# A change to a kernel

A Trainium2 kernel in Tile for eight cores. Each change is traced through the code before it is run; then its result is given, and at the end why.

## The inputs

From the reference program:

~~~python
D_MODEL = 2048
BATCH = 1
SEQ = 256
DEPTH = 1
HEAD_DIM = 64
SWA_HEADS = 16
SWA_KV_HEADS = 2
SWA_WINDOW = 128
DSA_HEADS = 8
DSA_KV_RANK = 128
IDX_HEADS = 8
IDX_DIM = 64
DSA_TOPK_MAX = 256
QBLOCK = 128
RET_HEADS = 8
RET_CHUNK = 128
A_WIDTH = SWA_HEADS * HEAD_DIM
B_WIDTH = DSA_HEADS * HEAD_DIM
C_WIDTH = RET_HEADS * HEAD_DIM
MIX_WIDTH = A_WIDTH + B_WIDTH + C_WIDTH
MIX_COLS = (
    A_WIDTH, SWA_KV_HEADS * HEAD_DIM, SWA_KV_HEADS * HEAD_DIM,
    B_WIDTH, DSA_KV_RANK, IDX_HEADS * IDX_DIM, IDX_DIM, IDX_HEADS,
    C_WIDTH, C_WIDTH, C_WIDTH, C_WIDTH,
)
MIX_IN_WIDTH = sum(MIX_COLS)
MIX_SPLITS = [int(v) for v in np.cumsum(MIX_COLS)[:-1]]
D_FF = 5504
N_MOD = 9
EPS = 1e-6
kernel_name = "hymba_style_swa_dsa_retention_macaron"
_drawn_inputs = setup_float32
def setup_float32(seed: int = 0) -> dict:
    key = jax.random.key(0)
    ks = jax.random.split(key, 17)
    f32 = jnp.float32
    nrm = lambda k, shp, sc: jax.random.normal(k, shp, f32) * sc
    return {
        "x": nrm(ks[0], (BATCH, SEQ, D_MODEL), 1.0),
        "c": nrm(ks[1], (BATCH, D_MODEL), 1.0),
        "ada_w": nrm(ks[2], (DEPTH, D_MODEL, N_MOD * D_MODEL), 0.5 * D_MODEL ** -0.5),
        "ada_b": nrm(ks[3], (DEPTH, N_MOD * D_MODEL), 0.01),
        "norm_g": 1.0 + nrm(ks[4], (DEPTH, 6, D_MODEL), 0.05),
        "ffn1_w_in": nrm(ks[5], (DEPTH, D_MODEL, 2 * D_FF), D_MODEL ** -0.5),
        "ffn1_w_out": nrm(ks[6], (DEPTH, D_FF, D_MODEL), D_FF ** -0.5),
        "ffn2_w_in": nrm(ks[7], (DEPTH, D_MODEL, 2 * D_FF), D_MODEL ** -0.5),
        "ffn2_w_out": nrm(ks[8], (DEPTH, D_FF, D_MODEL), D_FF ** -0.5),
        "mix_w_in": nrm(ks[9], (DEPTH, D_MODEL, MIX_IN_WIDTH), D_MODEL ** -0.5),
        "mix_w_out": nrm(ks[10], (DEPTH, MIX_WIDTH, D_MODEL), MIX_WIDTH ** -0.5),
        "swa_sinks": nrm(ks[11], (DEPTH, SWA_HEADS), 1.0),
        "dsa_kv_norm": 1.0 + nrm(ks[12], (DEPTH, DSA_KV_RANK), 0.05),
        "dsa_w_uk": nrm(ks[13], (DEPTH, DSA_KV_RANK, DSA_HEADS, HEAD_DIM), DSA_KV_RANK ** -0.5),
        "dsa_w_uv": nrm(ks[14], (DEPTH, DSA_KV_RANK, DSA_HEADS, HEAD_DIM), DSA_KV_RANK ** -0.5),
        "ret_norm": 1.0 + nrm(ks[15], (DEPTH, C_WIDTH), 0.05),
    }
def setup_float32(seed=0):
    import zlib
    import numpy as np
    out = dict(_drawn_inputs(seed))
    spreads = {}
    factors = {}
    for name, (base, spread) in spreads.items():
        noise = np.random.default_rng([zlib.crc32(name.encode()), seed]).standard_normal(out[name].shape)
        drawn = base * np.exp(spread * noise) if base else spread * noise
        out[name] = __import__('jax').numpy.asarray(drawn.astype(out[name].dtype))
    for name, factor in factors.items():
        out[name] = (out[name] * factor).astype(out[name].dtype)
    return out
def setup_inputs():
    return {k: jnp.asarray(v).astype(jnp.bfloat16) for k, v in setup_float32(0).items()}
~~~

## The kernel

This version passes the check below. Parts that the changes do not touch are left out, as marked.

~~~python
import math
import numpy as np
import concourse.bass as bass
from concourse import mybir
dt = mybir.dt
Alu = mybir.AluOpType
Act = mybir.ActivationFunctionType
AX = mybir.AxisListType
BF = dt.bfloat16
F32 = dt.float32
MESH = ("core_a", "core_b", "hbm")
NEG = -1.0e30
EPS = 1e-6
FF = 688
WN = 704 + 688
def input_shard_spec():
    return {
        "x": (None, MESH, None),
        "c": (None, MESH),
        "ada_w": (None, MESH, None),
        "ffn1_w_out": (None, MESH, None),
        "ffn2_w_out": (None, MESH, None),
        "swa_sinks": (None, MESH),
        "ret_norm": (None, MESH),
    }
# ... lines 26 to 42 left out
def kernel(tc, ins, outs):
    nc = tc.nc
    SYNC = mybir.DependencyInfo(mybir.DependencyClass.Sync, mybir.DependencyReason.DATA)
# ... lines 46 to 54 left out
    with es:
        cst = es.enter_context(tc.sbuf_pool(name="cst", bufs=1))
        wp = es.enter_context(tc.sbuf_pool(name="wp", bufs=1))
        tp = es.enter_context(tc.sbuf_pool(name="tp", bufs=1))
        pp = es.enter_context(tc.psum_pool(name="pp", bufs=8))
        def ps(name, dtype=F32):
            return pp.tile([128, 512 if dtype == F32 else 1024], dtype, name=name, tag="ps")
        def C(shape, dtype, name):
            return cst.tile(shape, dtype, name=name)
        def T(shape, dtype, name, bufs=1, tag=None):
            return tp.tile(shape, dtype, name=name, tag=tag or name, bufs=bufs)
        E = mybir.EngineType
# ... lines 67 to 70 left out
        idn = C([128, 128], BF, "idn")
# ... lines 72 to 90 left out
        BUDGET = [3.8]
        def load(out, in_, run=512):
            n = 1
            for d in in_.shape:
                n *= d
            us = n * 2 / 330e3 * (1 if run >= 512 else 2)
            i = nc.sync.dma_start(out=out, in_=in_)
            tot, j = us, len(loads) - 1
            while j >= 0 and tot + loads[j][1] <= BUDGET[0]:
                tot += loads[j][1]
                j -= 1
            if j >= 0:
                tc.add_manual_dep(i.ins, loads[j][0].ins.name, SYNC, reason="pace")
            if hold:
                tc.add_manual_dep(i.ins, hold.pop().ins.name, SYNC, reason="leave the queue to an exchange")
            loads.append((i, us))
            return i
        ada_v = ins["ada_w"][0].rearrange("(k p) n -> p k n", p=128)
        wa = [None] * 9
        def load_ada(n):
            w = wp.tile([128, 2, 2048], BF, name="wa", tag="wa", bufs=3)
            for k in range(2):
                for h in range(2):
                    load(w[:, k, 1024 * h:1024 * h + 1024], ada_v[:, k, 2048 * n + 1024 * h:2048 * n + 1024 * h + 1024])
            wa[n] = w
        def load_win(name, qs=range(8)):
            v = ins[name][0].rearrange("(k p) n -> p k n", p=128)
            out = []
            for q in qs:
                w = wp.tile([128, 2848], BF, name="wi", tag="wi", bufs=8)
                wv = w[:, 0:2 * WN].rearrange("p (k n) -> p k n", k=2)
                load(wv[:, :, 0:704], v[:, 2 * q:2 * q + 2, bass.ds(pid * FF, 704)])
                load(wv[:, :, 704:WN], v[:, 2 * q:2 * q + 2, bass.ds(pid * FF + 5504, FF)])
                out += [wv[:, 0], wv[:, 1]]
            return out
        def load_wout(name):
            v = ins[name][0]
            out = []
            for k in range(6):
                w = wp.tile([128, 2048], BF, name="wo", tag="wo", bufs=6)
# ... lines 131 to 139 left out
        wa[0], wa[1] = [wp.tile([128, 2, 2048], BF, name="wa", tag="wa", bufs=3) for _ in range(2)]
        def load_ada_half(h):
            for n in range(2):
                for k in range(2):
                    load(wa[n][:, k, 1024 * h:1024 * h + 1024],
                         ada_v[:, k, 2048 * n + 1024 * h:2048 * n + 1024 * h + 1024])
        load_ada_half(0)
        pid = nc.sync.partition_id()
# ... lines 148 to 164 left out
        def allgather(dst, src):
            s = cc.sems[next(semi)]
            inc = cc.remote_dma_broadcast_einops(dst, src, remote_sem=s, repeat="R p f -> S p R f")
            cc.wait_inc(s, inc, acquire=[dst])
        def alltoall(dst, src):
            s = cc.sems[next(semi)]
            inc = cc.remote_dma_broadcast_einops(dst, src, remote_sem=s, rearrange="R p S f -> S p R f")
            cc.wait_inc(s, inc, acquire=[dst])
# ... lines 173 to 179 left out
        pt = ps("ptx", BF)
        for k in range(16):
            nc.tensor.transpose(pt[:, 32 * k:32 * k + 32], xo[:, 128 * k:128 * k + 128], idn[0:32, 0:32])
        nc.vector.tensor_copy(xT[:].rearrange("p a t -> p (a t)"), pt[:, 0:512])
        def rstd_of(src_ps, n, scale, name):
            l = T([128, n], F32, name + "_l", tag="rs_l%d" % n, bufs=2)
            r = T([128, n], F32, name + "_r", tag="rs_r%d" % n, bufs=2)
            nc.scalar.activation(l[:], src_ps, Act.Ln, bias=epsc[:], scale=scale)
            nc.scalar.activation(r[:], l[:], Act.Exp, scale=-0.5)
            return r
        def token_rstd(src, name):
            sq = T([128, 16, 32], BF, "sq", bufs=2)
            nc.scalar.activation(sq[:].rearrange("p a b -> p (a b)"), src, Act.Square)
            p_ = ps("pst")
            for k in range(16):
                nc.tensor.matmul(p_[:, 0:32], ones[:], sq[:, k, :], start=(k == 0), stop=(k == 15))
            return rstd_of(p_[:, 0:32], 32, 1.0 / 2048, name)
        def bc_t(r):
            return r[:].unsqueeze(1).to_broadcast([128, 16, 32])
        def bc_k(v):
            return v.unsqueeze(2).to_broadcast([128, 16, 32])
# ... lines 201 to 213 left out
        nc.scalar.preload_act_table(Act.Silu)
        def mod_group(i, parts):
            n = 16 * len(parts)
            p_ = ps("pmod")
            for j, part in enumerate(parts):
                for t in range(16):
                    for k in range(2):
                        nc.tensor.matmul(p_[:, 16 * j + t:16 * j + t + 1], wa[part][:, k, 128 * t:128 * t + 128],
                                         cond[:, k:k + 1], start=(k == 0), stop=(k == 1))
            mp = C([128, n], F32, "mp%d" % i)
            nc.vector.tensor_copy(mp[:], p_[:, 0:n])
            allgather(md[i][:], mp[:])
        def mod_sum(i, parts):
            n = 16 * len(parts)
            m = C([128, n], F32, "mod%d" % i)
            nc.vector.tensor_reduce(m[:], md[i][:].rearrange("p r c -> p c r"), AX.X, Alu.add)
            nc.vector.tensor_tensor(m[:], m[:], adab[:, 16 * parts[0]:16 * parts[0] + n], Alu.add)
            return [m[:, 16 * j:16 * j + 16] for j in range(len(parts))]
        def warm(n):
            if n:
                w_ = ps("pwarm")
                for _ in range(n):
                    nc.tensor.matmul(w_[:, 0:512], idn[:], wrm[:], start=True, stop=True)
        def pre_vec(sc, i, name):
            v = C([128, 16], F32, name)
            nc.vector.scalar_tensor_tensor(v[:], sc, 1.0, gains[:, 16 * i:16 * i + 16], Alu.add, Alu.mult)
            return v[:]
        def post_vec(gt, i, w, name):
            v = C([128, 16], F32, name)
            nc.vector.scalar_tensor_tensor(v[:], gt, w, gains[:, 16 * i:16 * i + 16], Alu.mult, Alu.mult)
            return v[:]
        def mod0(h):
            p_ = ps("pmod")
            for j in range(2):
                for t in range(8):
                    for k in range(2):
                        c = 1024 * h + 128 * t
                        nc.tensor.matmul(p_[:, 8 * j + t:8 * j + t + 1], wa[j][:, k, c:c + 128], cond[:, k:k + 1],
                                         start=(k == 0), stop=(k == 1))
            mp = C([128, 16], F32, "mp0%d" % h)
            nc.vector.tensor_copy(mp[:], p_[:, 0:16])
            allgather(md0[h][:], mp[:])
        def scale0(h):
            m = C([128, 2, 8], F32, "mod0%d" % h)
            nc.vector.tensor_reduce(m[:].rearrange("p j t -> p (j t)"), md0[h][:].rearrange("p r c -> p c r"),
                                    AX.X, Alu.add)
            nc.vector.tensor_tensor(m[:], m[:], adab[:, 0:32].rearrange("p (j t) -> p j t", j=2)[:, :, 8 * h:8 * h + 8],
                                    Alu.add)
            a1 = C([128, 8], F32, "A1%d" % h)
            nc.vector.scalar_tensor_tensor(a1[:], m[:, 1], 1.0, gains[:, 8 * h:8 * h + 8], Alu.add, Alu.mult)
            for k in range(8):
                v = agA[:, :, 256 * h + 32 * k:256 * h + 32 * k + 32]
                nc.vector.tensor_scalar(v, v, a1[:, k:k + 1], m[:, 0, k:k + 1], Alu.mult, Alu.add)
        mod0(0)
        allgather(agA[:, :, 256:512], n1[:, 8:16].rearrange("p a b -> p (a b)"))
        pt = ps("ptr", BF)
# ... lines 270 to 272 left out
        gains = C([128, 128], F32, "gains")
# ... lines 274 to 305 left out
        Rt = C([128, 256], F32, "Rt")
# ... lines 307 to 313 left out
        ocT = C([128, 256], BF, "ocT")
        nc.gpsimd.memset(ocT[64:128, :], 0.0)
        c80 = C([128, 1], F32, "c80")
        nc.vector.memset(c80[:], 80.0)
        kvg = gains[:, 98:99]
        kvg8 = C([128, 1], F32, "kvg8")
        nc.vector.tensor_scalar(kvg8[:], kvg, 0.125, None, Alu.mult)
        idf = C([128, 128], F32, "idf")
        nc.vector.tensor_copy(idf[:], idn[:])
        def hk(ag, k):
            return ag[:, :, 32 * k:32 * k + 32]
        def ffn(ag, win, wout, mid=None, pre_out=None, early=None):
            pg = [ps("pg%d" % i) for i in range(6)]
            def mm(k, i):
                m = min(128, WN - 128 * i)
                nc.tensor.matmul(pg[i // 2][0:m, 256 * (i % 2):256 * (i % 2) + 256],
                                 win[k][:, 128 * i:128 * i + m], hk(ag, k),
                                 start=(k == 0 and i % 2 == 0), stop=(k == 15), skip_group_check=True)
            for k in range(12):
                if k == 4 and early:
                    early()
                for i in range(11):
                    mm(k, i)
            for lo, hi in ((0, 2), (2, 4), (4, 6), (6, 8), (8, 11)):
                for k in range(12, 16):
                    for i in range(lo, hi):
                        mm(k, i)
            sg = T([128, 6, 256], BF, "sg")
            act = act0
            def fl(t):
                return t.rearrange("p a b -> p (a b)")
            for b in range(3):
                nc.scalar.activation(fl(sg[64:128, 2 * b:2 * b + 2]), pg[b][0:64, :], Act.Silu)
                n = 512 if b < 2 else 256
                nc.scalar.activation(fl(sg[0:64, 2 * b + 1:2 * b + 1 + n // 256]), pg[b][64:128, 0:n], Act.Silu)
            nc.scalar.preload_act_table_set("natural_log_exp_and_others")
            nc.vector.tensor_tensor(act[64:128, 0, :], sg[64:128, 0, :], pg[2][64:128, 256:512], Alu.mult)
# ... lines 351 to 369 left out
            py = ps("py")
# ... lines 371 to 373 left out
        def evict_out(a2s, c, h, po):
            o = a2s[:, c].rearrange("p s j t -> p j s t")[:, 2 * h:2 * h + 2]
            i_ = po[:].rearrange("p (j s t) -> p j s t", j=2, s=8)
            if h == 0:
                nc.vector.tensor_copy(o, i_)
            else:
                nc.scalar.copy(o, i_)
        def send(c):
            alltoall(a2d[:, c], a2s[:, c].rearrange("p s j t -> p s (j t)"))
        def sum8(c, py, first=True):
            for r in range(8):
                nc.tensor.matmul(py[:, 128 * c:128 * c + 128], idn[:], a2d[:, c, r, :],
                                 start=(first and r == 0), stop=(r == 7), skip_group_check=True)
        def post(py, Gv, name):
            ry = token_rstd(py[:], name)
            u = T([128, 16, 32], F32, "u")
            nc.vector.tensor_tensor(u[:], py[:].rearrange("p (k t) -> p k t", k=16), bc_k(Gv), Alu.mult)
            nc.vector.tensor_tensor(u[:], u[:], bc_t(ry), Alu.mult)
            nc.vector.tensor_tensor(xT[:], xT[:], u[:], Alu.add)
        def pre(Av, sh, ag, name, silu=False):
            rx = token_rstd(xflat, name)
            u = T([128, 16, 32], F32, "u2", tag="u")
            nc.vector.tensor_tensor(u[:], xT[:], bc_k(Av), Alu.mult)
            h = T([128, 16, 32], BF, "hown", bufs=2)
            for lo in (0, 8):
                hs = slice(lo, lo + 8)
                nc.vector.tensor_tensor(u[:, hs], u[:, hs], rx[:].unsqueeze(1).to_broadcast([128, 8, 32]), Alu.mult)
                nc.vector.tensor_tensor(h[:, hs], u[:, hs], sh[:, hs].unsqueeze(2).to_broadcast([128, 8, 32]), Alu.add)
                allgather(ag[:, :, 32 * lo:32 * lo + 256], h[:, hs].rearrange("p a b -> p (a b)"))
            if silu:
                nc.scalar.preload_act_table(Act.Silu)
            return h
        def second_half():
            mod0(1)
            scale0(1)
        py1 = ffn(hT1, win1, wout1, mid=lambda: mod_group(1, [2, 3, 4]), early=second_half)
        gt1, sh2, sc2 = mod_sum(1, [2, 3, 4])
        G1 = post_vec(gt1, 1, 0.5, "G1")
        A2 = pre_vec(sc2, 2, "A2")
        mv = ins["mix_w_in"][0].rearrange("(k p) n -> p k n", p=128)
        wz, wzv = [], []
        for q in range(4):
            w = wp.tile([128, 2848], BF, name="wi", tag="wi", bufs=8)
            wv = w[:].rearrange("p (k n) -> p k n", k=4)
            for h in (0, 2):
                load(wv[:, h:h + 2, 0:712], mv[:, 4 * q + h:4 * q + h + 2, 1792:2504])
            wz += [wv[:, i] for i in range(4)]
            wzv.append(wv)
        wqk = C([128, 16, 128], BF, "wqk")
        wkb, waq, wga, wvv = [wp.tile([128, 2848], BF, name="wi", tag="wi", bufs=8)[:, 0:2048].rearrange(
            "p (k n) -> p k n", k=16) for _ in range(4)]
        def strip(w, lo, n, col):
            st = 512 // n
            for k in range(0, 16, st):
                load(w[:, k:k + st, lo:lo + n], mv[:, k:k + st, bass.ds(col, n)], run=2 * n)
        BUDGET[0] = 2.8
        strip(wkb, 64, 64, pid * 64 + 1280)
        for q in range(4):
            nc.gpsimd.tensor_copy(wkb[:, 4 * q:4 * q + 4, 0:64], wzv[q][:, :, 640:704])
        strip(waq, 0, 128, pid * 128)
        strip(wga, 0, 64, pid * 64 + 4040)
        strip(wga, 64, 64, (pid >> 2) * 64 + 1024)
        strip(wvv, 0, 64, (pid >> 2) * 64 + 1152)
        strip(wvv, 64, 64, pid * 64 + 3528)
        strip(wqk, 0, 64, pid * 64 + 2504)
        strip(wqk, 64, 64, pid * 64 + 3016)
        mo = ins["mix_w_out"][0]
        wom = [wp.tile([128, 2048], BF, name="wo", tag="wo", bufs=6) for _ in range(6)]
        nc.gpsimd.memset(wom[1][64:128, :], 0.0)
        for h in range(2):
            cs = slice(1024 * h, 1024 * h + 1024)
            load(wom[0][:, cs], mo[bass.ds(pid * 128, 128), cs])
            load(wom[1][0:64, cs], mo[bass.ds(pid * 64 + 1536, 64), cs])
        load_ada(5)
        for g in range(4):
            for h in range(2):
                cs = slice(1024 * h, 1024 * h + 1024)
                load(wom[2 + g][:, cs], mo[1024 + 128 * g:1152 + 128 * g, cs])
        for n in (6, 7):
            load_ada(n)
        post(py1, G1, "ry1")
        psw = [ps("psw%d" % u) for u in range(2)]
        for u in range(2):
            nc.tensor.matmul(psw[u][:, 0:384], idf[:], swab[:, u], start=True, stop=False, skip_group_check=True)
        pda = ps("pda")
        nc.tensor.matmul(pda[:], idf[:], alib[:].rearrange("p a b -> p (a b)"), start=True, stop=False,
                         skip_group_check=True)
        h2 = pre(A2, sh2, agB, "rx2")
        warm(3)
        wukT = C([128, 128], BF, "wukT")
        pt = ps("ptk", BF)
        nc.tensor.transpose(pt[:, 0:128], wuk[:], idn[:])
        nc.scalar.copy(wukT[:], pt[:, 0:128])
        nc.scalar.activation(Rt[:], Rt[:], Act.Exp, scale=tab[:, 5:6])
        nc.gpsimd.tensor_tensor(Rt[:], Rt[:], E0[:], Alu.mult)
        sink4 = C([128, 2, 2], F32, "sink4")
        p_ = ps("psk")
# ... lines 471 to 474 left out
        for m in range(4):
            for k in range(16):
                nc.tensor.matmul(p_[:, 32 * m:32 * m + 32], wz[k][:, 128 + 128 * m:256 + 128 * m], h2[:, k, :],
                                 start=(k == 0), stop=(k == 15))
        for u in range(2):
            nc.vector.tensor_copy(iqT[:, u], p_[64 * u:64 * u + 64, 0:128])
        p_ = ps("piw")
        for k in range(16):
            nc.tensor.matmul(p_[0:32, 0:8], h2[:, k, :], wz[k][:, 704:712], start=(k == 0), stop=(k == 15))
        iw32 = T([32, 8], F32, "iw32")
        nc.vector.tensor_copy(iw32[:], p_[0:32, 0:8])
# ... lines 486 to 489 left out
        iwc = T([128, 2], F32, "iwc")
        nc.vector.tensor_reduce(iwc[:], iwm[:], AX.X, Alu.add)
        warm(4)
        ag = agB
        def proj(p_, w, ks=range(16), m=128):
            for k in ks:
                nc.tensor.matmul(p_[0:m, 0:256], w(k), hk(ag, k), start=(k == 0), stop=(k == 15),
                                 skip_group_check=True)
        p_ = ps("pik")
        proj(p_, lambda k: wkb[:, k, :])
        ikT = T([64, 256], BF, "ikT")
        qh = T([128, 256], BF, "qh")
        nc.scalar.copy(ikT[:], p_[0:64, 0:256])
        nc.scalar.copy(qh[64:128, :], p_[64:128, 0:256])
        paq = ps("paq")
        proj(paq, lambda k: waq[:, k, :], range(4))
        W = T([128, 2, 256], F32, "Wsc")
        for u in range(2):
            plg = ps("plg")
            nc.tensor.matmul(plg[:, 0:256], iqT[:, u, :], ikT[:], start=True, stop=True)
            nc.vector.tensor_scalar(W[:, u], plg[:, 0:256], 0.0, iwc[:, u:u + 1], Alu.max, Alu.mult)
        proj(paq, lambda k: waq[:, k, :], range(4, 10))
        psc = ps("psc")
        nc.tensor.matmul(psc[:, 0:256], rep[:], W[:, 0], start=True, stop=False)
        proj(paq, lambda k: waq[:, k, :], range(10, 11))
        nc.tensor.matmul(psc[:, 0:256], rep[:], W[:, 1], start=False, stop=True)
        proj(paq, lambda k: waq[:, k, :], range(11, 16))
        aqT = T([128, 256], BF, "aqT")
        nc.scalar.mul(aqT[:], paq[:, 0:256], 0.125)
        pql = ps("pql")
        nc.tensor.matmul(pql[:, 0:256], wukT[64:128, :], qh[64:128, :], start=True, stop=True)
        qls = T([128, 8, 32], BF, "qls")
        nc.scalar.mul(qls[:].rearrange("p s t -> p (s t)"), pql[:, 0:256], kvg8[:])
        alltoall(qld[:], qls[:])
        s0 = T([128, 256], F32, "s0")
        s1 = T([128, 256], F32, "s1")
        nc.vector.tensor_tensor(s0[:], psc[:, 0:256], Cm[:], Alu.add)
        state = [s0, s1]
        def topk(n):
            for _ in range(n):
                cur, oth = state
                m8 = T([128, 8], F32, "m8", bufs=2)
                nc.vector.max(m8[:], cur[:])
                nc.vector.match_replace(oth[:], m8[:], cur[:], -3.0e38)
                state[:] = [oth, cur]
        pga = ps("pga")
        proj(pga, lambda k: wga[:, k, :])
        akT = T([128, 256], BF, "akT")
        nc.scalar.copy(akT[0:64, :], pga[64:128, 0:256])
        nc.scalar.copy(akT[64:128, :], pga[64:128, 0:256])
        sg_ = T([64, 256], F32, "sg_")
        silT = T([64, 256], F32, "silT")
        nc.scalar.activation(sg_[:], pga[0:64, 0:256], Act.Relu, bias=c80[0:64, :])
        topk(3)
        pkv = ps("pkv")
        proj(pkv, lambda k: wz[k][:, 0:128], range(5))
        pr = T([128, 2, 384], BF, "pr")
        m4 = T([128, 2, 2], F32, "m4")
        e4 = T([128, 2, 2], F32, "e4")
        d4 = T([128, 2, 2], F32, "d4")
        cols = ((0, 128), (128, 384))
        for u in range(2):
            q = aqT[64 * u:64 * u + 64]
            kk = akT[64 * u:64 * u + 64]
            nc.tensor.matmul(psw[u][:, 0:128], q[:, 0:128], kk[:, 0:128], start=False, stop=True,
                             skip_group_check=True)
            nc.tensor.matmul(psw[u][:, 128:384], q[:, 128:256], kk[:, 0:256], start=False, stop=True,
                             skip_group_check=True)
        proj(pkv, lambda k: wz[k][:, 0:128], range(5, 16))
        kvT = T([128, 256], BF, "kvT")
        nc.scalar.copy(kvT[:], pkv[:, 0:256])
        for u in range(2):
            for b in range(2):
                lo, hi = cols[b]
                nc.vector.tensor_reduce(m4[:, u, b:b + 1], psw[u][:, lo:hi], AX.X, Alu.max)
        nc.vector.tensor_tensor(m4[:], m4[:], sink4[:], Alu.max)
        nc.vector.tensor_tensor(d4[:], sink4[:], m4[:], Alu.subtract)
        nc.vector.tensor_scalar(m4[:], m4[:], -1.0, None, Alu.mult)
        topk(2)
        pck = ps("pck")
        proj(pck, lambda k: wqk[:, k, :], range(5))
        ptk = ps("ptk2", BF)
        for b in range(2):
            nc.tensor.transpose(ptk[:, 128 * b:128 * b + 128], kvT[:, 128 * b:128 * b + 128], idn[:])
        proj(pck, lambda k: wqk[:, k, :], range(5, 16))
        cn = T([128, 2, 128], BF, "cn")
        cms = T([128, 2], F32, "cms")
        nc.scalar.activation(d4[:], d4[:], Act.Exp)
        for u in range(2):
            for b in range(2):
                lo, hi = cols[b]
                nc.scalar.activation(pr[:, u, lo:hi], psw[u][:, lo:hi], Act.Exp, bias=m4[:, u, b:b + 1],
                                     accum_out=e4[:, u, b:b + 1])
        for b in range(2):
            csq = T([128, 128], F32, "csq", bufs=2)
            nc.scalar.activation(csq[:], ptk[:, 128 * b:128 * b + 128], Act.Square, accum_out=cms[:, b:b + 1])
        cr = rstd_of(cms[:], 2, 1.0 / 128, "cr")
        for b in range(2):
            nc.scalar.mul(cn[:, b, :], ptk[:, 128 * b:128 * b + 128], cr[:, b:b + 1])
        nc.vector.tensor_tensor(e4[:], e4[:], d4[:], Alu.add)
        nc.vector.reciprocal(e4[:], e4[:])
        for u in range(2):
            for b in range(2):
                lo, hi = cols[b]
                nc.gpsimd.tensor_scalar(pr[:, u, lo:hi], pr[:, u, lo:hi], e4[:, u, b:b + 1], None, Alu.mult)
        cq = T([64, 256], BF, "cq")
        ck = T([64, 256], BF, "ck")
        nc.scalar.copy(cq[:], pck[0:64, 0:256])
        nc.scalar.copy(ck[:], pck[64:128, 0:256])
        topk(2)
        pv = ps("pvv")
        proj(pv, lambda k: wvv[:, k, :], range(8))
        proj(pv, lambda k: wvv[:, k, :], range(8, 16))
        cT = T([128, 256], BF, "cT")
        pt = ps("ptc", BF)
        for b in range(2):
            nc.tensor.transpose(pt[:, 128 * b:128 * b + 128], cn[:, b, :], idn[:])
        nc.scalar.copy(cT[:], pt[:, 0:256])
        vvT = T([128, 256], BF, "vvT")
        nc.scalar.copy(vvT[:], pv[:, 0:256])
        nc.scalar.activation(sg_[:], sg_[:], Act.Exp, bias=c80[0:64, :], scale=-1.0)
        nc.scalar.activation(sg_[:], sg_[:], Act.Ln, bias=1.0)
        nc.scalar.activation(sg_[:], sg_[:], Act.Exp, scale=-1.0)
        prs = ps("prs")
        nc.tensor.matmul(prs[:, 0:256], ck[:, 0:128], cq[:, 0:256], start=True, stop=True, skip_group_check=True)
        nc.tensor.matmul(prs[:, 256:384], ck[:, 128:256], cq[:, 128:256], start=True, stop=True,
                         skip_group_check=True)
        qlT = T([128, 2, 128], BF, "qlT")
        nc.vector.tensor_copy(qlT[:].rearrange("p u (g t) -> p u g t", g=4),
                              qld[:].rearrange("p (g u) t -> p u g t", u=2))
        for u in range(2):
            nc.tensor.matmul(pda[:, 256 * u:256 * u + 256], qlT[:, u, :], cT[:], start=False, stop=True,
                             skip_group_check=True)
        rs = T([128, 384], BF, "rs")
        nc.vector.tensor_tensor(rs[:, 0:256], prs[:, 0:256], Rt[:], Alu.mult)
        nc.vector.tensor_tensor(rs[:, 256:384], prs[:, 256:384], Rt[:, 0:128], Alu.mult)
        pt = ps("ptv", BF)
        for b in range(2):
            nc.tensor.transpose(pt[:, 128 * b:128 * b + 128], vvT[:, 128 * b:128 * b + 128], idn[:])
        tv = T([128, 2, 128], BF, "tv")
        nc.scalar.copy(tv[:].rearrange("p a b -> p (a b)"), pt[:, 0:256])
        topk(1)
        selb = T([128, 256], F32, "selb")
        nc.vector.tensor_scalar(selb[:], state[0][:], -2.0e38, NEG, Alu.is_gt, Alu.mult)
        pro = ps("pro")
        nc.tensor.matmul(pro[:, 0:64], rs[:, 0:128], tv[:, 0, 64:128], start=True, stop=True)
        nc.tensor.matmul(pro[:, 64:128], rs[:, 128:256], tv[:, 0, 64:128], start=True, stop=False)
        nc.tensor.matmul(pro[:, 64:128], rs[:, 256:384], tv[:, 1, 64:128], start=False, stop=True)
        da = T([128, 2, 256], F32, "da", tag="Wsc")
        dp = T([128, 2, 256], BF, "dp")
        dm = T([128, 2], F32, "dm")
        de = T([128, 2], F32, "de")
        nc.vector.tensor_tensor(da[:], pda[:].rearrange("p (u k) -> p u k", u=2),
                                selb[:].unsqueeze(1).to_broadcast([128, 2, 256]), Alu.add)
        nc.vector.tensor_tensor(silT[:], sg_[:], pga[0:64, 0:256], Alu.mult)
        bst = T([128, 2, 6], F32, "bst")
        bag = T([128, 2, 2], F32, "bag")
        for b in range(2):
            nc.vector.bn_stats(bst[:, b], pro[:, 64 * b:64 * b + 64])
        for b in range(2):
            nc.vector.bn_aggr(bag[:, b], bst[:, b])
        nc.vector.tensor_reduce(dm[:], da[:], AX.X, Alu.max, negate=True)
        rr = rstd_of(bag[:, :, 1], 2, 1.0, "rr")
        warm(8)
        pt = ps("ptp", BF)
        for u in range(2):
            for j in range(3):
                nc.tensor.transpose(pt[:, 128 * (3 * u + j):128 * (3 * u + j) + 128],
                                    pr[:, u, 128 * j:128 * j + 128], idn[:])
        prT = T([128, 6, 128], BF, "prT")
        nc.scalar.copy(prT[:].rearrange("p a b -> p (a b)"), pt[:, 0:768])
        poa = ps("poa")
        for u in range(2):
            o = poa[64 * u:64 * u + 64]
            nc.tensor.matmul(o[:, 0:128], tv[:, 0, 0:64], prT[:, 3 * u, :], start=True, stop=True,
                             skip_group_check=True)
            nc.tensor.matmul(o[:, 128:256], tv[:, 0, 0:64], prT[:, 3 * u + 1, :], start=True, stop=False,
                             skip_group_check=True)
            nc.tensor.matmul(o[:, 128:256], tv[:, 1, 0:64], prT[:, 3 * u + 2, :], start=False, stop=True,
                             skip_group_check=True)
        nmr = T([128, 2], F32, "nmr")
        nc.vector.scalar_tensor_tensor(nmr[:], bag[:, :, 0], -1.0, rr[:], Alu.mult, Alu.mult)
        on = T([128, 2, 64], BF, "on")
        for b in range(2):
            nc.vector.tensor_scalar(on[:, b], pro[:, 64 * b:64 * b + 64], bag[:, b, 0:1], rr[:, b:b + 1],
                                    Alu.subtract, Alu.mult)
        for u in range(2):
            nc.scalar.activation(dp[:, u], da[:, u], Act.Exp, bias=dm[:, u:u + 1], accum_out=de[:, u:u + 1])
        oaT = T([128, 256], BF, "oaT")
        nc.scalar.copy(oaT[:], poa[:, 0:256])
        pt = ps("pto", BF)
        for b in range(2):
            nc.tensor.transpose(pt[0:64, 128 * b:128 * b + 128], on[:, b], idn[:])
        nc.vector.reciprocal(de[:], de[:])
        for u in range(2):
            nc.vector.tensor_scalar(dp[:, u], dp[:, u], de[:, u:u + 1], None, Alu.mult)
        nc.vector.scalar_tensor_tensor(ocT[0:64, :], pt[0:64, 0:256], gains[0:64, 99:100], silT[:], Alu.mult, Alu.mult)
        def out_heads(c):
            for h in range(2):
                po = ps("po")
                for j in range(2):
                    jt = 4 * c + 2 * h + j
                    o = po[:, 256 * j:256 * j + 256]
                    nc.tensor.matmul(o, wom[0][:, 128 * jt:128 * jt + 128], oaT[:], start=True, stop=False)
                    nc.tensor.matmul(o, wom[1][:, 128 * jt:128 * jt + 128], ocT[:], start=False, stop=True)
                evict_out(a2s, c, h, po)
            send(c)
        dpT = [T([128, 256], BF, "dpT%d" % b) for b in range(2)]
        for b in range(2):
            pt = ps("ptd", BF)
            for u in range(2):
                nc.tensor.transpose(pt[:, 128 * u:128 * u + 128], dp[:, u, 128 * b:128 * b + 128], idn[:])
            if b == 0:
                nc.vector.tensor_copy(dpT[b][:], pt[:, 0:256])
            else:
                nc.scalar.copy(dpT[b][:], pt[:, 0:256])
        out_heads(0)
        p_ = ps("pol")
        for b in range(2):
            nc.tensor.matmul(p_[:, 0:256], cn[:, b, :], dpT[b][:], start=(b == 0), stop=(b == 1))
        olT = T([128, 256], BF, "olT")
        nc.vector.tensor_scalar(olT[:], p_[:, 0:256], kvg, None, Alu.mult)
        out_heads(1)
        mod_group(2, [5])
        p_ = ps("pob")
        for u in range(2):
            for g in range(4):
                h = 2 * g + u
                nc.tensor.matmul(p_[64 * u:64 * u + 64, 32 * g:32 * g + 32], wuv[:, 64 * h:64 * h + 64],
                                 olT[:, 128 * u + 32 * g:128 * u + 32 * g + 32], start=True, stop=True,
                                 skip_group_check=True)
        obT = T([128, 4, 32], BF, "obT")
        nc.vector.tensor_copy(obT[:].rearrange("p a b -> p (a b)"), p_[:, 0:128])
        out_heads(2)
        out_heads(3)
        (gt2,) = mod_sum(2, [5])
        G2 = post_vec(gt2, 3, 1.0, "G2")
        y2 = ps("y2")
        for kt in range(16):
            for g in range(4):
                nc.tensor.matmul(y2[:, 32 * kt:32 * kt + 32], wom[2 + g][:, 128 * kt:128 * kt + 128], obT[:, g, :],
                                 start=(kt == 0 and g == 0), stop=False, skip_group_check=True)
        mod_group(4, [6, 7])
        for c in range(4):
            sum8(c, y2, False)
        BUDGET[0] = 2.4
        win2 = load_win("ffn2_w_in", range(4))
        BUDGET[0] = 3.8
        win2 += load_win("ffn2_w_in", range(4, 8))
        load_ada(8)
# ... lines 740 to 743 left out
        pre(A3, sh3, agA, "rx3", silu=True)
        warm(10)
        py3 = ffn(agA, win2, wout2, pre_out=lambda: mod_group(3, [8]))
        (gt3,) = mod_sum(3, [8])
        G3 = post_vec(gt3, 5, 0.5, "G3")
        ry = token_rstd(py3[:], "ry3")
        u = T([128, 16, 32], F32, "u")
        nc.vector.tensor_tensor(u[:], py3[:].rearrange("p (k t) -> p k t", k=16), bc_k(G3), Alu.mult)
        x16 = T([128, 4, 4, 32], BF, "x16", tag="hown", bufs=2)
        orow = T([128, 512], BF, "orow", tag="sq", bufs=2)
        ov = outs[0][0].rearrange("(r t) (a f) -> a t r f", r=8, a=4)
        for q in range(2):
            b2 = slice(2 * q, 2 * q + 2)
            def half(t):
                return t.rearrange("p (a b) t -> p b a t", b=4)[:, b2]
            r4 = ry[:].unsqueeze(1).unsqueeze(1).to_broadcast([128, 2, 4, 32])
            uh = half(u[:])
            nc.vector.tensor_tensor(uh, uh, r4, Alu.mult)
            nc.vector.tensor_tensor(x16[:, b2], half(xT[:]), uh, Alu.add)
            pt = ps("ptf", BF)
            for b in range(2):
                nc.tensor.transpose(pt[:, 128 * b:128 * b + 128], x16[:, 2 * q + b].rearrange("p a t -> p (a t)"),
                                    idn[:])
            nc.scalar.copy(orow[:, 256 * q:256 * q + 256], pt[:, 0:256])
            allgather(agB[:, :, 256 * q:256 * q + 256], orow[:, 256 * q:256 * q + 256])
        for q in range(2):
            cs = slice(256 * q, 256 * q + 256)
            for a in range(4):
                (nc.sync if a % 2 == 0 else nc.scalar).dma_start(out=ov[a][:, :, cs], in_=agB[32 * a:32 * a + 32, :, cs])
~~~

## The check

Each version is built for the chip and then run in the instruction-level simulator with its race detector on. The run must end, and the outputs must be finite and agree with the reference within bounds. A version can fail by a data race, a semaphore race, a deadlock, NaN or inf, wrong values, a read of memory that it has not written, or a refusal by the build. The simulator fills memory that was never written with NaN and refuses most reads of bytes that still belong to an earlier tile. Tile gives a tile its slot at its first write; tiles of one tag take their slots in the order in which the code first writes them, while other ready work may be reordered; a deadlock over slots is found when the kernel is built.

## Change 1, to the kernel above

~~~diff
--- before.py
+++ after.py
@@ -420,7 +420,7 @@
             wz += [wv[:, i] for i in range(4)]
             wzv.append(wv)
         wqk = C([128, 16, 128], BF, "wqk")
-        wkb, waq, wga, wvv = [wp.tile([128, 2848], BF, name="wi", tag="wi", bufs=8)[:, 0:2048].rearrange(
+        wkb, waq, wkv, wcg = [wp.tile([128, 2848], BF, name="wi", tag="wi", bufs=8)[:, 0:2048].rearrange(
             "p (k n) -> p k n", k=16) for _ in range(4)]
         def strip(w, lo, n, col):
             st = 512 // n
@@ -431,12 +431,13 @@
         for q in range(4):
             nc.gpsimd.tensor_copy(wkb[:, 4 * q:4 * q + 4, 0:64], wzv[q][:, :, 640:704])
         strip(waq, 0, 128, pid * 128)
-        strip(wga, 0, 64, pid * 64 + 4040)
-        strip(wga, 64, 64, (pid >> 2) * 64 + 1024)
-        strip(wvv, 0, 64, (pid >> 2) * 64 + 1152)
-        strip(wvv, 64, 64, pid * 64 + 3528)
+        BUDGET[0] = 3.8
+        strip(wkv, 0, 64, (pid >> 2) * 64 + 1024)
+        strip(wkv, 64, 64, (pid >> 2) * 64 + 1152)
         strip(wqk, 0, 64, pid * 64 + 2504)
         strip(wqk, 64, 64, pid * 64 + 3016)
+        strip(wcg, 0, 64, pid * 64 + 3528)
+        strip(wcg, 64, 64, pid * 64 + 4040)
         mo = ins["mix_w_out"][0]
         wom = [wp.tile([128, 2048], BF, name="wo", tag="wo", bufs=6) for _ in range(6)]
         nc.gpsimd.memset(wom[1][64:128, :], 0.0)
@@ -445,6 +446,7 @@
             load(wom[0][:, cs], mo[bass.ds(pid * 128, 128), cs])
             load(wom[1][0:64, cs], mo[bass.ds(pid * 64 + 1536, 64), cs])
         load_ada(5)
+        BUDGET[0] = 2.8
         for g in range(4):
             for h in range(2):
                 cs = slice(1024 * h, 1024 * h + 1024)
@@ -532,17 +534,16 @@
                 nc.vector.max(m8[:], cur[:])
                 nc.vector.match_replace(oth[:], m8[:], cur[:], -3.0e38)
                 state[:] = [oth, cur]
-        pga = ps("pga")
-        proj(pga, lambda k: wga[:, k, :])
+        pkv = ps("pkv")
+        proj(pkv, lambda k: wkv[:, k, :])
         akT = T([128, 256], BF, "akT")
-        nc.scalar.copy(akT[0:64, :], pga[64:128, 0:256])
-        nc.scalar.copy(akT[64:128, :], pga[64:128, 0:256])
-        sg_ = T([64, 256], F32, "sg_")
-        silT = T([64, 256], F32, "silT")
-        nc.scalar.activation(sg_[:], pga[0:64, 0:256], Act.Relu, bias=c80[0:64, :])
+        nc.scalar.copy(akT[0:64, :], pkv[0:64, 0:256])
+        nc.scalar.copy(akT[64:128, :], pkv[0:64, 0:256])
+        avT = T([64, 256], BF, "avT")
+        nc.scalar.copy(avT[:], pkv[64:128, 0:256])
         topk(3)
-        pkv = ps("pkv")
-        proj(pkv, lambda k: wz[k][:, 0:128], range(5))
+        pck = ps("pck")
+        proj(pck, lambda k: wqk[:, k, :], range(6))
         pr = T([128, 2, 384], BF, "pr")
         m4 = T([128, 2, 2], F32, "m4")
         e4 = T([128, 2, 2], F32, "e4")
@@ -555,9 +556,11 @@
                              skip_group_check=True)
             nc.tensor.matmul(psw[u][:, 128:384], q[:, 128:256], kk[:, 0:256], start=False, stop=True,
                              skip_group_check=True)
-        proj(pkv, lambda k: wz[k][:, 0:128], range(5, 16))
-        kvT = T([128, 256], BF, "kvT")
-        nc.scalar.copy(kvT[:], pkv[:, 0:256])
+        pt = ps("pta", BF)
+        for b in range(2):
+            nc.tensor.transpose(pt[:, 64 * b:64 * b + 64], avT[:, 128 * b:128 * b + 128], idn[0:64, 0:64])
+        tva = T([128, 2, 64], BF, "tva")
+        nc.scalar.copy(tva[:].rearrange("p a b -> p (a b)"), pt[:, 0:128])
         for u in range(2):
             for b in range(2):
                 lo, hi = cols[b]
@@ -565,125 +568,137 @@
         nc.vector.tensor_tensor(m4[:], m4[:], sink4[:], Alu.max)
         nc.vector.tensor_tensor(d4[:], sink4[:], m4[:], Alu.subtract)
         nc.vector.tensor_scalar(m4[:], m4[:], -1.0, None, Alu.mult)
-        topk(2)
-        pck = ps("pck")
-        proj(pck, lambda k: wqk[:, k, :], range(5))
-        ptk = ps("ptk2", BF)
-        for b in range(2):
-            nc.tensor.transpose(ptk[:, 128 * b:128 * b + 128], kvT[:, 128 * b:128 * b + 128], idn[:])
-        proj(pck, lambda k: wqk[:, k, :], range(5, 16))
-        cn = T([128, 2, 128], BF, "cn")
-        cms = T([128, 2], F32, "cms")
         nc.scalar.activation(d4[:], d4[:], Act.Exp)
+        proj(pck, lambda k: wqk[:, k, :], range(6, 16))
+        topk(1)
         for u in range(2):
             for b in range(2):
                 lo, hi = cols[b]
                 nc.scalar.activation(pr[:, u, lo:hi], psw[u][:, lo:hi], Act.Exp, bias=m4[:, u, b:b + 1],
                                      accum_out=e4[:, u, b:b + 1])
-        for b in range(2):
-            csq = T([128, 128], F32, "csq", bufs=2)
-            nc.scalar.activation(csq[:], ptk[:, 128 * b:128 * b + 128], Act.Square, accum_out=cms[:, b:b + 1])
-        cr = rstd_of(cms[:], 2, 1.0 / 128, "cr")
-        for b in range(2):
-            nc.scalar.mul(cn[:, b, :], ptk[:, 128 * b:128 * b + 128], cr[:, b:b + 1])
+        pz = ps("pz")
+        proj(pz, lambda k: wz[k][:, 0:128], range(6))
+        cq = T([64, 256], BF, "cq")
+        ck = T([64, 256], BF, "ck")
+        nc.vector.tensor_copy(cq[:], pck[0:64, 0:256])
+        nc.scalar.copy(ck[:], pck[64:128, 0:256])
         nc.vector.tensor_tensor(e4[:], e4[:], d4[:], Alu.add)
         nc.vector.reciprocal(e4[:], e4[:])
         for u in range(2):
             for b in range(2):
                 lo, hi = cols[b]
-                nc.gpsimd.tensor_scalar(pr[:, u, lo:hi], pr[:, u, lo:hi], e4[:, u, b:b + 1], None, Alu.mult)
-        cq = T([64, 256], BF, "cq")
-        ck = T([64, 256], BF, "ck")
-        nc.scalar.copy(cq[:], pck[0:64, 0:256])
-        nc.scalar.copy(ck[:], pck[64:128, 0:256])
-        topk(2)
-        pv = ps("pvv")
-        proj(pv, lambda k: wvv[:, k, :], range(8))
-        proj(pv, lambda k: wvv[:, k, :], range(8, 16))
-        cT = T([128, 256], BF, "cT")
-        pt = ps("ptc", BF)
-        for b in range(2):
-            nc.tensor.transpose(pt[:, 128 * b:128 * b + 128], cn[:, b, :], idn[:])
-        nc.scalar.copy(cT[:], pt[:, 0:256])
-        vvT = T([128, 256], BF, "vvT")
-        nc.scalar.copy(vvT[:], pv[:, 0:256])
-        nc.scalar.activation(sg_[:], sg_[:], Act.Exp, bias=c80[0:64, :], scale=-1.0)
-        nc.scalar.activation(sg_[:], sg_[:], Act.Ln, bias=1.0)
-        nc.scalar.activation(sg_[:], sg_[:], Act.Exp, scale=-1.0)
+                (nc.gpsimd if u == 0 else nc.vector).tensor_scalar(
+                    pr[:, u, lo:hi], pr[:, u, lo:hi], e4[:, u, b:b + 1], None, Alu.mult)
+        topk(1)
         prs = ps("prs")
         nc.tensor.matmul(prs[:, 0:256], ck[:, 0:128], cq[:, 0:256], start=True, stop=True, skip_group_check=True)
         nc.tensor.matmul(prs[:, 256:384], ck[:, 128:256], cq[:, 128:256], start=True, stop=True,
                          skip_group_check=True)
+        proj(pz, lambda k: wz[k][:, 0:128], range(6, 16))
+        rs = T([128, 384], BF, "rs")
+        nc.vector.tensor_tensor(rs[:, 0:256], prs[:, 0:256], Rt[:], Alu.mult)
+        nc.vector.tensor_tensor(rs[:, 256:384], prs[:, 256:384], Rt[:, 0:128], Alu.mult)
+        kvT = T([128, 256], BF, "kvT")
+        nc.scalar.copy(kvT[:], pz[:, 0:256])
         qlT = T([128, 2, 128], BF, "qlT")
         nc.vector.tensor_copy(qlT[:].rearrange("p u (g t) -> p u g t", g=4),
                               qld[:].rearrange("p (g u) t -> p u g t", u=2))
+        topk(1)
+        pcg = ps("pcg")
+        def projt(b, ks):
+            for k in ks:
+                nc.tensor.matmul(pcg[:, 128 * b:128 * b + 128], ag[:, 4 * b:4 * b + 4, 32 * k:32 * k + 32], wcg[:, k, :],
+                                 start=(k == 0 and b == 0), stop=(k == 15), skip_group_check=True)
+        projt(0, range(10))
+        ptk = ps("ptk2", BF)
+        for b in range(2):
+            nc.tensor.transpose(ptk[:, 128 * b:128 * b + 128], kvT[:, 128 * b:128 * b + 128], idn[:])
+        cn = T([128, 2, 128], BF, "cn")
+        cms = T([128, 2], F32, "cms")
+        for b in range(2):
+            csq = T([128, 128], F32, "csq", bufs=2)
+            nc.scalar.activation(csq[:], ptk[:, 128 * b:128 * b + 128], Act.Square, accum_out=cms[:, b:b + 1])
+        cr = rstd_of(cms[:], 2, 1.0 / 128, "cr")
+        for b in range(2):
+            nc.scalar.mul(cn[:, b, :], ptk[:, 128 * b:128 * b + 128], cr[:, b:b + 1])
+        projt(0, range(10, 16))
+        projt(1, range(8))
+        ptp = [ps("ptp%d" % u, BF) for u in range(2)]
+        prT = [T([128, 3, 128], BF, "prT%d" % u) for u in range(2)]
+        def swa_t(u):
+            for j in range(3):
+                nc.tensor.transpose(ptp[u][:, 128 * j:128 * j + 128], pr[:, u, 128 * j:128 * j + 128], idn[:])
+        swa_t(1)
+        nc.scalar.copy(prT[1][:].rearrange("p a b -> p (a b)"), ptp[1][:, 0:384])
+        projt(1, range(8, 16))
+        cT = T([128, 256], BF, "cT")
+        pt = ps("ptc", BF)
+        for b in range(2):
+            nc.tensor.transpose(pt[:, 128 * b:128 * b + 128], cn[:, b, :], idn[:])
+        pcv = pcg[:, 0:256].rearrange("p (b n) -> p b n", b=2)
+        tvc = T([128, 2, 64], BF, "tvc")
+        nc.scalar.copy(tvc[:], pcv[:, :, 0:64])
+        nc.vector.tensor_copy(cT[:], pt[:, 0:256])
+        sg_ = T([128, 2, 64], F32, "sg_")
+        silT = T([128, 2, 64], F32, "silT")
+        swa_t(0)
+        pro = ps("pro")
+        nc.tensor.matmul(pro[:, 0:64], rs[:, 0:128], tvc[:, 0], start=True, stop=True)
+        nc.tensor.matmul(pro[:, 64:128], rs[:, 128:256], tvc[:, 0], start=True, stop=False)
+        nc.tensor.matmul(pro[:, 64:128], rs[:, 256:384], tvc[:, 1], start=False, stop=True)
         for u in range(2):
             nc.tensor.matmul(pda[:, 256 * u:256 * u + 256], qlT[:, u, :], cT[:], start=False, stop=True,
                              skip_group_check=True)
-        rs = T([128, 384], BF, "rs")
-        nc.vector.tensor_tensor(rs[:, 0:256], prs[:, 0:256], Rt[:], Alu.mult)
-        nc.vector.tensor_tensor(rs[:, 256:384], prs[:, 256:384], Rt[:, 0:128], Alu.mult)
-        pt = ps("ptv", BF)
-        for b in range(2):
-            nc.tensor.transpose(pt[:, 128 * b:128 * b + 128], vvT[:, 128 * b:128 * b + 128], idn[:])
-        tv = T([128, 2, 128], BF, "tv")
-        nc.scalar.copy(tv[:].rearrange("p a b -> p (a b)"), pt[:, 0:256])
+        nc.scalar.copy(prT[0][:].rearrange("p a b -> p (a b)"), ptp[0][:, 0:384])
+        nc.scalar.activation(sg_[:], pcv[:, :, 64:128], Act.Relu, bias=c80[:])
+        nc.scalar.activation(sg_[:], sg_[:], Act.Exp, bias=c80[:], scale=-1.0)
+        nc.scalar.activation(sg_[:], sg_[:], Act.Ln, bias=1.0)
+        nc.scalar.activation(sg_[:], sg_[:], Act.Exp, scale=-1.0)
         topk(1)
+        bst = T([128, 2, 6], F32, "bst")
+        bag = T([128, 2, 2], F32, "bag")
+        for b in range(2):
+            nc.vector.bn_stats(bst[:, b], pro[:, 64 * b:64 * b + 64])
+        for b in range(2):
+            nc.vector.bn_aggr(bag[:, b], bst[:, b])
+        rr = rstd_of(bag[:, :, 1], 2, 1.0, "rr")
+        topk(1)
+        poa = ps("poa")
+        for u in (1, 0):
+            o = poa[64 * u:64 * u + 64]
+            nc.tensor.matmul(o[:, 0:128], tva[:, 0], prT[u][:, 0, :], start=True, stop=True,
+                             skip_group_check=True)
+            nc.tensor.matmul(o[:, 128:256], tva[:, 0], prT[u][:, 1, :], start=True, stop=False,
+                             skip_group_check=True)
+            nc.tensor.matmul(o[:, 128:256], tva[:, 1], prT[u][:, 2, :], start=False, stop=True,
+                             skip_group_check=True)
+        oaT = T([128, 256], BF, "oaT")
+        nc.scalar.copy(oaT[:], poa[:, 0:256])
+        nc.vector.tensor_tensor(silT[:], sg_[:], pcv[:, :, 64:128], Alu.mult)
+        onf = T([128, 2, 64], F32, "onf")
+        on = T([128, 2, 64], BF, "on")
+        for b in range(2):
+            nc.vector.tensor_scalar(onf[:, b], pro[:, 64 * b:64 * b + 64], bag[:, b, 0:1], rr[:, b:b + 1],
+                                    Alu.subtract, Alu.mult)
+        nc.vector.tensor_tensor(on[:], onf[:], silT[:], Alu.mult)
+        pt = ps("pto", BF)
+        for b in range(2):
+            nc.tensor.transpose(pt[0:64, 128 * b:128 * b + 128], on[:, b], idn[:])
+        nc.scalar.mul(ocT[0:64, :], pt[0:64, 0:256], gains[0:64, 99:100])
         selb = T([128, 256], F32, "selb")
         nc.vector.tensor_scalar(selb[:], state[0][:], -2.0e38, NEG, Alu.is_gt, Alu.mult)
-        pro = ps("pro")
-        nc.tensor.matmul(pro[:, 0:64], rs[:, 0:128], tv[:, 0, 64:128], start=True, stop=True)
-        nc.tensor.matmul(pro[:, 64:128], rs[:, 128:256], tv[:, 0, 64:128], start=True, stop=False)
-        nc.tensor.matmul(pro[:, 64:128], rs[:, 256:384], tv[:, 1, 64:128], start=False, stop=True)
         da = T([128, 2, 256], F32, "da", tag="Wsc")
         dp = T([128, 2, 256], BF, "dp")
         dm = T([128, 2], F32, "dm")
         de = T([128, 2], F32, "de")
         nc.vector.tensor_tensor(da[:], pda[:].rearrange("p (u k) -> p u k", u=2),
                                 selb[:].unsqueeze(1).to_broadcast([128, 2, 256]), Alu.add)
-        nc.vector.tensor_tensor(silT[:], sg_[:], pga[0:64, 0:256], Alu.mult)
-        bst = T([128, 2, 6], F32, "bst")
-        bag = T([128, 2, 2], F32, "bag")
-        for b in range(2):
-            nc.vector.bn_stats(bst[:, b], pro[:, 64 * b:64 * b + 64])
-        for b in range(2):
-            nc.vector.bn_aggr(bag[:, b], bst[:, b])
         nc.vector.tensor_reduce(dm[:], da[:], AX.X, Alu.max, negate=True)
-        rr = rstd_of(bag[:, :, 1], 2, 1.0, "rr")
-        warm(8)
-        pt = ps("ptp", BF)
-        for u in range(2):
-            for j in range(3):
-                nc.tensor.transpose(pt[:, 128 * (3 * u + j):128 * (3 * u + j) + 128],
-                                    pr[:, u, 128 * j:128 * j + 128], idn[:])
-        prT = T([128, 6, 128], BF, "prT")
-        nc.scalar.copy(prT[:].rearrange("p a b -> p (a b)"), pt[:, 0:768])
-        poa = ps("poa")
-        for u in range(2):
-            o = poa[64 * u:64 * u + 64]
-            nc.tensor.matmul(o[:, 0:128], tv[:, 0, 0:64], prT[:, 3 * u, :], start=True, stop=True,
-                             skip_group_check=True)
-            nc.tensor.matmul(o[:, 128:256], tv[:, 0, 0:64], prT[:, 3 * u + 1, :], start=True, stop=False,
-                             skip_group_check=True)
-            nc.tensor.matmul(o[:, 128:256], tv[:, 1, 0:64], prT[:, 3 * u + 2, :], start=False, stop=True,
-                             skip_group_check=True)
-        nmr = T([128, 2], F32, "nmr")
-        nc.vector.scalar_tensor_tensor(nmr[:], bag[:, :, 0], -1.0, rr[:], Alu.mult, Alu.mult)
-        on = T([128, 2, 64], BF, "on")
-        for b in range(2):
-            nc.vector.tensor_scalar(on[:, b], pro[:, 64 * b:64 * b + 64], bag[:, b, 0:1], rr[:, b:b + 1],
-                                    Alu.subtract, Alu.mult)
         for u in range(2):
             nc.scalar.activation(dp[:, u], da[:, u], Act.Exp, bias=dm[:, u:u + 1], accum_out=de[:, u:u + 1])
-        oaT = T([128, 256], BF, "oaT")
-        nc.scalar.copy(oaT[:], poa[:, 0:256])
-        pt = ps("pto", BF)
-        for b in range(2):
-            nc.tensor.transpose(pt[0:64, 128 * b:128 * b + 128], on[:, b], idn[:])
         nc.vector.reciprocal(de[:], de[:])
         for u in range(2):
             nc.vector.tensor_scalar(dp[:, u], dp[:, u], de[:, u:u + 1], None, Alu.mult)
-        nc.vector.scalar_tensor_tensor(ocT[0:64, :], pt[0:64, 0:256], gains[0:64, 99:100], silT[:], Alu.mult, Alu.mult)
         def out_heads(c):
             for h in range(2):
                 po = ps("po")
@@ -694,6 +709,8 @@
                     nc.tensor.matmul(o, wom[1][:, 128 * jt:128 * jt + 128], ocT[:], start=False, stop=True)
                 evict_out(a2s, c, h, po)
             send(c)
+        out_heads(0)
+        out_heads(1)
         dpT = [T([128, 256], BF, "dpT%d" % b) for b in range(2)]
         for b in range(2):
             pt = ps("ptd", BF)
@@ -703,14 +720,13 @@
                 nc.vector.tensor_copy(dpT[b][:], pt[:, 0:256])
             else:
                 nc.scalar.copy(dpT[b][:], pt[:, 0:256])
-        out_heads(0)
+        out_heads(2)
         p_ = ps("pol")
         for b in range(2):
             nc.tensor.matmul(p_[:, 0:256], cn[:, b, :], dpT[b][:], start=(b == 0), stop=(b == 1))
         olT = T([128, 256], BF, "olT")
         nc.vector.tensor_scalar(olT[:], p_[:, 0:256], kvg, None, Alu.mult)
-        out_heads(1)
-        mod_group(2, [5])
+        out_heads(3)
         p_ = ps("pob")
         for u in range(2):
             for g in range(4):
@@ -720,8 +736,7 @@
                                  skip_group_check=True)
         obT = T([128, 4, 32], BF, "obT")
         nc.vector.tensor_copy(obT[:].rearrange("p a b -> p (a b)"), p_[:, 0:128])
-        out_heads(2)
-        out_heads(3)
+        mod_group(2, [5])
         (gt2,) = mod_sum(2, [5])
         G2 = post_vec(gt2, 3, 1.0, "G2")
         y2 = ps("y2")
~~~

### Trace

1. Hunks, in order.
 - `wga, wvv` become `wkv, wcg`: tag `wi`, still four tiles.
 - The strips are reordered and regrouped, with `BUDGET` 3.8 until after `load_ada(5)`, then 2.8.
 - `pga` gives way to `pkv` from `wkv`; `akT` reads rows 0:64 and `avT` rows 64:128; six `pck` trips follow.
 - `pta` transposes `avT` into `tva`.
 - The large hunk adds `pz` (latent KV), the token-major `pcg` (`projt`), split `ptp`/`prT`, 128-partition `sg_`/`silT`, `onf` and an earlier `poa`, and splits `topk`.
 - `out_heads(0..3)` move around `dpT`, `pol` and `pob`; `mod_group(2, [5])` moves after `out_heads(3)`.

2. Do the new strips fetch the right columns? The cumulative `MIX_COLS` are 1024 (SWA k), 1152 (SWA v), 1280 (DSA q), 1792 (latent), 1920, 2432, 2496, 2504 (ret q), 3016 (ret k), 3528 (ret v), 4040 (gate). `wkv` holds k in columns 0:64 and v in 64:128. `wcg` holds v in 0:64 and the gate in 64:128. With n=64, `st` is 8, so k=0 and k=8 cover all 16 slabs, each written before its first read. Addresses agree.

3. Can the `wi` tag block? The eight win1 tiles are followed by four `wz` and then `wkb, waq, wkv, wcg`, which makes eight. Every win1 tile is released by `ffn` matmuls, none of which needs these loads. The win2 loads come after `mod_group(4, [6, 7])` and wait for `wz`, `wkb`, `waq`, `wkv`, `wcg`, whose last readers (`pz`, `pik`, `paq`, `pkv`, `pcg`) do not wait for win2. Pacing edges point only to earlier loads, `loads[j][0]`. The number of `load` calls in these strips is the same. No cycle appears.

4. The SWA part. `proj(pkv, ...)` puts weight columns on partitions, so `pkv[0:64]` is k and `pkv[64:128]` is v. `akT` receives k in both halves, so `akT[64 * u:64 * u + 64]` is filled for u=0 and 1. `avT` is [64, 256]; its transpose takes [64, 128] with `idn[0:64, 0:64]` to `pt[:, 64 * b:64 * b + 64]`, [128, 64] bf16 in a bf16 PSUM tile. The runs are even and 4-byte aligned. `tva[:, b]` is tokens by dims, as the old `tv[:, b, 0:64]` was.

5. Does `pcg` accumulate correctly with only one `start`? For b=0, k=0 the flag clears the bits of the whole bank on all four quadrants (M = 4*32 = 128), then sets columns 0:128. Trips k=1..15 add there. For b=1, k=0 has `start` false; columns 128:256 have clear bits, so it overwrites, and k=1..15 add. The Trainium skill's PSUM page gives this idiom for disjoint columns. Transposes between the trips write `ptk`, `ptp`, which are other tiles and so other banks. Both halves need the same `wcg` and `ag`, and PE completes matmuls in program order; b=1 has no readiness earlier than b=0.

6. Are the operands of `projt` in shape? The stationary `ag[:, 4 * b:4 * b + 4, 32 * k:32 * k + 32]` is 128 partitions by 4×32 = 128 columns; partitions come from dim 0, later dims step inside the row. Moving `wcg[:, k, :]` is [128, 128]. The output is token rows 128b..128b+127, matching `hk` order, where ranks 0..3 are the first 128 tokens. That is lhsT.T @ rhs, tokens by columns. The shapes hold.

7. `pcv` is `p b n`; `tvc` takes 0:64 and the gate 64:128, both after k=15 of b=1. `pro` uses `tvc[:, 0]` and `tvc[:, 1]` where the old code used `tv[:, b, 64:128]`. The start on `pro[:, 64:128]` clears bits after group 0:64 has closed; data stays.

8. Gate arithmetic: `Relu(x+80)`, then `Exp(80 - that)` = exp(-max(x,-80)), `Ln(1+.)`, `Exp(-.)` gives the sigmoid. `c80[:]` was memset on all 128 partitions. `silT` multiplies by the gate, one PSUM input only. `on = onf * silT` is tokens by channels; after the transpose, `gains[0:64, 99:100]` scales per channel. The old order applied gain and gate after the transpose; the product commutes. `ocT[64:128]` keeps its memset.

9. Does `topk` still run eight times? 3+1+1+1+1+1 = 8, as 3+2+2+1 did. The last call precedes `selb`, and `state[0]` then holds the eighth result.

10. PSUM slots, eight. At `pck`: `psw` ×2, `pda`, `pkv`, `pck`, perhaps `psc` and `pql`, whose readers are already issued: seven. `pta` makes eight; beyond that, `psw` is released by the `Exp` trips before `pz` needs a slot. Then `pda, pck, pz, prs`; then `pda, pz, prs, pcg, ptk2`; then `pda, pcg, ptp1, ptc, ptp0, pro` plus a draining `ptk2`: seven. `poa` and `pto` follow released `ptp1`, `ptc`. Each reader that frees a slot needs only earlier tiles. `ptp[1]` is first written before `ptp[0]`, in code order. No cycle.

11. `poa` with u=1 first: rows 64:128, quadrants 2 and 3; `start` there leaves quadrants 0 and 1 alone. Inside a half, 0:128 closes before 128:256 starts. `prT[u]` j=0,1,2 match key blocks 0; 0; 1.

12. `pr` scaling on gpsimd for u=0 and vector for u=1 touches disjoint SBUF regions, with Tile making the waits. `swa_t(u)` reads after its own scaling. `cq` by vector from PSUM is legal.

13. Space: removed per partition 1024+1024 (`sg_`, `silT`), 512 (`vvT`), 512 (`tv`), 1536 (`prT`), 8 (`nmr`) = 4616; added 512+512+512+256+256+1536+512 = 4096. It shrinks.

14. Exchanges: could a peer's `a2d` be overwritten while still read? Any `send` in `out_heads` needs `agB` from all ranks, and each rank broadcasts `h2` after `post(py1, ...)`, which follows its `sum8`. Reordering the sends changes nothing there. `mod_group(2)` takes its semaphore later, in the same order on every core. How `semi` is made is left out, so no reuse can be shown. `load_ada(8)` waits for a `wa` slot that `mod_group(2)` or `(4)` frees, both traced earlier.

15. Stale names: `pga`, `wga`, `wvv`, `pv`, `tv`, `vvT`, `nmr` have no remaining reader in the printed lines. `cT` is copied while `pt` is still `ptc`; `pto` rebinds it later. `obT`, `olT`, `cn` are written before use.

16. No fault was reached. The riskiest new access is the b=1 half of `pcg` without its own start; `start=(k == 0 and b == 0)` on the shared bank closes it. The residual doubt is the three-dimensional stationary operand and the unseen semaphore list. The forecast is that the version passes.

Verdict before the run: it passes the check (chance of passing: 85 in 100).

### Result

The version was refused by the build.

~~~text
AssertionError: matmul: the stationary operand (lhsT) lowers to [[4096, 128], [512, 4], [1, 32]], which must be a [K, M] pattern with exactly one free dimension (got 3 dims including the partition dim); slice or rearrange lhsT so its free dims merge (the compiler back end: "RHS AP can only have one free dimension")
~~~

## Trying a fix

The build refuses a stationary operand that lowers to [[4096, 128], [512, 4], [1, 32]]. In `projt` that operand is `ag[:, 4 * b:4 * b + 4, 32 * k:32 * k + 32]`: 128 partitions, four ranks 512 elements apart, and 32 tokens one apart. Ranks and tokens cannot merge, because 512 is not 32, so two free dimensions remain where one is allowed. Step 6 counted 128 columns but not dimensions. The old `proj` passes `hk(ag, k)` only as the moving operand; the change's token-major `projt` made it stationary. A repair can supply the 128 tokens of a half contiguously. Copying eight slabs at a time into a [128, 8, 128] bf16 tile does that. It takes 2048 bytes, exactly a tile of tag `u` and less than the 3072 of `sg`, so existing slots can serve. No other printed stationary operand has two unmergeable free dimensions.

~~~diff
--- before.py
+++ after.py
@@ -606,7 +606,13 @@
         topk(1)
         pcg = ps("pcg")
+        slab = [None]
         def projt(b, ks):
             for k in ks:
-                nc.tensor.matmul(pcg[:, 128 * b:128 * b + 128], ag[:, 4 * b:4 * b + 4, 32 * k:32 * k + 32], wcg[:, k, :],
+                if k % 8 == 0:
+                    slab[0] = T([128, 8, 128], BF, "agt", tag="u" if k == 0 else "sg")
+                    nc.vector.tensor_copy(slab[0][:].rearrange("p k (r t) -> p k r t", r=4),
+                                          ag[:, 4 * b:4 * b + 4, 32 * k:32 * k + 256].rearrange(
+                                              "p r (k t) -> p k r t", t=32))
+                nc.tensor.matmul(pcg[:, 128 * b:128 * b + 128], slab[0][:, k % 8, :], wcg[:, k, :],
                                  start=(k == 0 and b == 0), stop=(k == 15), skip_group_check=True)
         projt(0, range(10))
~~~

Each stationary slice is now 128 adjacent elements, one free dimension, with the same token order. Four copies cover k 0 to 7 and 8 to 15 of both halves. A slot is rewritten only after matmuls issued earlier, so no slot cycle appears, and no bytes are added. The remaining risks are a left-out line that still uses tag `u` or `sg`, and a second fault in the parts never simulated, such as PSUM order or the unseen semaphore list. Chance of passing: 77 in 100.

The patched version passed the check.

The run confirms that the contiguous slabs satisfy the build and that the rest of the change passes the check; the patched version was not run on a chip. The patch cures the fault and keeps `pcg` token-major. It gives up the direct read of `agB`: four `nc.vector.tensor_copy` instructions now precede groups of trips. Untested here: one matmul per rank, with a `start` for each quadrant.

## Why change 1 failed

The rule comes from the build's message: the stationary operand must be a [K, M] pattern with exactly one free dimension, while a moving operand in this kernel may have two.

Before the change nothing printed broke it. In `proj` and in `ffn` the matmuls read the gathered `ag` through `hk(ag, k)`, which also has two free dimensions, but always as the moving operand.

On a chip. The build refuses this version, so no program exists and nothing reaches a chip.

The trace in hindsight. Step 6 went wrong. It reached the exact operand and closed with "The shapes hold.", having assumed that two free dims are as good as one in the stationary place. The printed code showed the pattern: `hk` with k up to 15 reaches element 512 of each rank slab of `agB`, so the rank step is at least 512 elements, the slice keeps 32, and the dims cannot merge. It also showed that each such slice that enters a matmul in the printed passing code sits in the moving place, while the printed stationary operands are single runs such as `wz[k][:, 0:128]` or `h2[:, k, :]`. Step 16 then named the three-dimensional stationary operand as residual doubt without following it.

To carry over. When a change gives a matmul a new stationary operand, for instance by swapping its two operands, write out the step and count of each free dim of the new stationary operand and check that they merge into one; a gathered buffer sliced across rank slabs that served as the moving operand may not.
